# A change to a kernel

A Trainium2 kernel in Tile. Each change is traced through the code before it is run; then its result is given, and at the end why.

## The inputs

From the reference program:

~~~python
D_MODEL = 1024
BATCH = 1
SEQ = 256
DEPTH = 2
N_EVEN = (DEPTH + 1) // 2
N_ODD = DEPTH // 2
N_VRES = max(N_EVEN - 1, 0)
MIX_HALF = D_MODEL // 2
RW_WIDTH = MIX_HALF
RW_HEAD_DIM = 64
RW_HEADS = RW_WIDTH // RW_HEAD_DIM
RW_DECAY_RANK = 64
RW_ICLR_RANK = 64
RW_GATE_RANK = 128
RW_VRES_RANK = 32
RW_SHIFT_COLS = 3 * RW_WIDTH + RW_DECAY_RANK + RW_ICLR_RANK + RW_GATE_RANK
RW_SPLITS = (RW_WIDTH, 2 * RW_WIDTH, 3 * RW_WIDTH, 3 * RW_WIDTH + RW_DECAY_RANK,
             3 * RW_WIDTH + RW_DECAY_RANK + RW_ICLR_RANK)
RW_LN_EPS = 64e-5
POOL_WIDTH = MIX_HALF
POOL_WINDOWS = (2, 4, 8, 16)
POOL_GROUPS = len(POOL_WINDOWS)
POOL_GROUP_DIM = POOL_WIDTH // POOL_GROUPS
EVEN_IN = RW_SHIFT_COLS + POOL_WIDTH
EVEN_MIX = RW_WIDTH + POOL_WIDTH
DA_WIDTH = MIX_HALF
DA_HEAD_DIM = 64
DA_VALUE_DIM = 2 * DA_HEAD_DIM
DA_HEADS = DA_WIDTH // DA_VALUE_DIM
DA_QK_COLS = DA_HEADS * 2 * DA_HEAD_DIM
ROPE_THETA = 10000.0
Q_BLOCK = 128
SUBLN_EPS = 1e-5
S5_WIDTH = MIX_HALF
def setup_inputs(seed=0):
    out = dict(first_inputs(seed))
    for name, value in second_inputs(seed + 1).items():
        if name != "x":
            out[name + "_2"] = value
    return out
def setup_inputs(seed=0):
    import zlib
    import numpy as np
    out = dict(_drawn_inputs(seed))
    spreads = {}
    factors = {'rw_a0': 2.94,
     'rw_ln_g': 3.434,
     'rw_ln_b': 2.908,
     'da_q_norm': 4.146,
     'da_k_norm': 6.255,
     'da_lam_q1': 3.899,
     'da_lam_k1': 5.083,
     'da_subln': 4.423,
     's5_a_re': 64.0,
     's5_a_im': 24.928,
     's5_log_step': 23.016,
     's5_b_re': 25.064,
     's5_b_im': 30.112,
     's5_c_re': 25.528,
     's5_c_im': 28.512,
     'moe_b_group': 3.385,
     'moe_b_expert': 3.596,
     'conv_b_2': 3.132,
     'd_skip_2': 6.34,
     'ssd_norm_w_2': 4.168,
     'norm_ffn_w_2': 2.98,
     'final_norm_w_2': 8.259}
    for name, (base, spread) in spreads.items():
        noise = np.random.default_rng([zlib.crc32(name.encode()), seed]).standard_normal(out[name].shape)
        drawn = base * np.exp(spread * noise) if base else spread * noise
        out[name] = jnp.asarray(drawn.astype(out[name].dtype))
    for name, factor in factors.items():
        out[name] = (out[name] * factor).astype(out[name].dtype)
    return out
~~~

## The kernel

This version passes the check below. Parts that the changes do not touch are left out, as marked.

~~~python
import math
from contextlib import ExitStack
import numpy as np
import concourse.bass as bass
import concourse.tile as tile
from concourse import mybir
from concourse._compat import with_exitstack
F32 = mybir.dt.float32
F32R = mybir.dt.float32r
I32 = mybir.dt.int32
AF = mybir.ActivationFunctionType
OP = mybir.AluOpType
AX = mybir.AxisListType
T = 256
D = 1024
P = 128
NK = D // P
KT = 2
SLOTS = 32
GROUP = 4
# ... lines 21 to 28 left out
OPLAN = {
    "a": "xsxsxsxsxssxstsxsxsxsts", "h0": "x", "h1": "x", "h2": "s", "h3": "s", "h4": "", "h5": "s", "h6": "",
# ... lines 31 to 40 left out
def _parts(x):
    out = []
    for bits in (10, 12, 24):
        e = math.floor(math.log2(abs(x)))
        step = 2.0 ** (e - bits + 1)
        v = math.floor(x / step) * step
# ... lines 47 to 63 left out
class Stream:
# ... lines 65 to 71 left out
    def step(self, n=1):
        for _ in range(2 * n - (self.mid is not None)):
            self.half()
# ... lines 75 to 102 left out
    def through(self, n):
        while self.done < len(self.at) and self.at[self.done][0] < n:
            self.step()
class Model:
    def __init__(self, ctx, tc, I, out, taps=None):
# ... lines 108 to 120 left out
        self.nsplit, self.on_pool = 0, 0
# ... lines 122 to 170 left out
    def s(self, tag, shape, dt=F32):
        n = int(np.prod(shape[1:])) * 4
        cls, bufs = SM_CLASS.get(tag) or (("s4", 5) if n > 2048 else ("s2", 6) if n > 1024 else ("s1", 9) if n > 256 else ("s0", 15))
        return self.sm.tile(list(shape), dt, tag=cls, name=self.name(tag), bufs=bufs)
# ... lines 175 to 185 left out
    def columns(self, name, vecs):
# ... lines 187 to 189 left out
        rows = self.s("vrows", [P, P])
        r = 0
        for _, ap, off, n in vecs:
            self.dma(rows[r:r + n // P], rows_of(ap, off, n // P))
            r += n // P
        pt = self.psum("mm")
        nc.tensor.transpose(pt[:, :total], rows[:total], self.ident[:total, :total])
# ... lines 197 to 209 left out
    def load_split(self, w, row0, nrow, col0, ncol, steps, first=False):
        nc, raw = self.nc, []
        def load(i):
# ... lines 213 to 218 left out
            def split():
# ... lines 220 to 225 left out
                eng = nc.gpsimd if after in (0, 1) or self.on_pool and self.nsplit % self.on_pool == 0 else nc.vector
                eng.tensor_tensor(lo, src, hi.bitcast(F32), op=OP.subtract)
# ... lines 228 to 230 left out
    def split(self, hi, lo, src):
        self.nc.scalar.activation(hi, src, AF.Copy)
        self.nc.vector.tensor_tensor(lo, src, hi.bitcast(F32), op=OP.subtract)
# ... lines 234 to 245 left out
        nb, st = ncol // P, {}
# ... lines 247 to 264 left out
        st = {}
# ... lines 266 to 296 left out
    def norm_t(self, gain, warm=0):
# ... lines 298 to 309 left out
        for k in range(NK):
# ... lines 311 to 314 left out
            nc.vector.scalar_tensor_tensor(lo, src, g, hi.bitcast(F32), op0=OP.mult, op1=OP.subtract)
# ... lines 316 to 342 left out
    def turner(self, cc, gain, xT):
        banks = {}
        def turn(t, half):
# ... lines 346 to 353 left out
            for j in range(4 * t):
# ... lines 355 to 357 left out
                self.nc.vector.scalar_tensor_tensor(lo, src, g, hi.bitcast(F32), op0=OP.mult, op1=OP.subtract)
# ... lines 359 to 361 left out
    def scales(self):
        rr = [self.rstd(t) for t in range(2)]
        pr = self.psum("sml")
        for t in range(2):
            self.nc.tensor.matmul(pr[:, t * P:(t + 1) * P], rr[t].to_broadcast([P, P]), self.ident, start=t == 0, stop=t == 1)
# ... lines 367 to 369 left out
    def moe_ahead(self, l):
# ... lines 371 to 376 left out
        nc.vector.tensor_tensor(wr, wr, gcol.unsqueeze(2).to_broadcast([P, NK, 36]), op=OP.mult)
# ... lines 378 to 404 left out
    def moe(self, l, ahead=None, middle=None, after=None):
        nc, I, tc = self.nc, self.I, self.tc
        V, G, A, E = nc.vector, nc.gpsimd, nc.scalar, nc.tensor
# ... lines 408 to 417 left out
        tc.keep_in_program_order(A.activation(h_hi[0], xg[0], AF.Copy, scale=rr[0]))
        A.activation(xg[0], xg[0], AF.Copy, scale=rr[0])
        G.tensor_tensor(h_lo[0], xg[0], h_hi[0].bitcast(F32), op=OP.subtract)
        A.activation(h_hi[1], xg[1], AF.Copy, scale=rr[1])
        def low(j0):
            js = slice(j0, j0 + 4)
            tc.keep_in_program_order(V.scalar_tensor_tensor(h_lo[1][:, js], xg[1][:, js], rr[1], h_hi[1][:, js].bitcast(F32), op0=OP.mult, op1=OP.subtract))
# ... lines 425 to 427 left out
        def top(v, n):
# ... lines 429 to 436 left out
            V.tensor_tensor(oh, c, mi.unsqueeze(2).to_broadcast([P, 2, n]), op=OP.is_equal)
# ... lines 438 to 441 left out
        V.tensor_tensor(el, lg[:, :, 4:36].rearrange("p t (g e) -> p t g e", g=4),
                        goh.unsqueeze(3).to_broadcast([P, 2, 4, 8]), op=OP.mult)
# ... lines 444 to 446 left out
        mine, other = es.unsqueeze(3).to_broadcast([P, 2, 8, 8]), es.unsqueeze(2).to_broadcast([P, 2, 8, 8])
        V.tensor_tensor(eq, other, mine, op=OP.is_equal)
        V.tensor_tensor(cmp[:, :, :, 0:8], other, mine, op=OP.is_gt)
        V.tensor_tensor(cmp[:, :, :, 8:16], eq, self.earlier.unsqueeze(1).to_broadcast([P, 2, 8, 8]), op=OP.mult)
        rank = self.s("rank", [P, 2, 8])
        V.tensor_reduce(rank, cmp, axis=AX.X, op=OP.add)
        both = self.s("both", [P, 2, 8])
        V.tensor_scalar(both, rank, 1.5, None, op0=OP.is_lt)
        def by_expert(dst, src):
            V.tensor_tensor(dst.rearrange("p t (g e) -> p t g e", g=4), src.unsqueeze(2).to_broadcast([P, 2, 4, 8]),
                            goh.unsqueeze(3).to_broadcast([P, 2, 4, 8]), op=OP.mult)
# ... lines 458 to 461 left out
        before = self.masks[:, 2, :]
# ... lines 463 to 468 left out
        V.tensor_tensor(ge, lg[:, :, 0:4], gm.unsqueeze(2).to_broadcast([P, 2, 4]), op=OP.subtract)
        oh1, oh2, e2 = (self.s(n, [P, 2, 8]) for n in ("oh1", "oh2", "e2"))
        m1, m2 = self.s("m1", [P, 2]), self.s("m2", [P, 2])
        V.tensor_scalar(oh1, rank, 0.5, None, op0=OP.is_lt)
        V.tensor_tensor(oh2, both, oh1, op=OP.subtract)
        V.tensor_reduce(m1, es, axis=AX.X, op=OP.max)
        V.tensor_tensor(e2, es, oh2, op=OP.mult)
        V.tensor_reduce(m2, e2, axis=AX.X, op=OP.add)
        ex = self.s("ex", [P, 2])
        V.tensor_tensor(ex, m2, m1, op=OP.subtract)
        A.activation(ge, ge, AF.Exp)
        A.activation(ex, ex, AF.Exp)
        gate = self.s("gate", [P, 2, 32])
        def gates():
# ... lines 483 to 490 left out
            V.tensor_tensor(oh1, oh1, w1.unsqueeze(2).to_broadcast([P, 2, 8]), op=OP.mult)
            V.tensor_tensor(oh2, oh2, w2.unsqueeze(2).to_broadcast([P, 2, 8]), op=OP.mult)
# ... lines 493 to 547 left out
    def expert_weights(self, l, g, tiles, last=False, between=None):
# ... lines 549 to 555 left out
        def loads():
            for to, name in ((wg, "moe_w_gate"), (wu, "moe_w_up")):
                for i in range(2):
                    to.append([load([P, 4, 512], I[name][l, e].rearrange("(p j) f -> p j f", j=NK)[:, i * 4:(i + 1) * 4, :]) for e in ee])
# ... lines 560 to 570 left out
    def expert_group(self, g, weights, h_hi, h_lo, pos, gate, meanwhile, last):
# ... lines 572 to 576 left out
        rows = [slice(a * SLOTS, (a + 1) * SLOTS) for a in range(GROUP)]
        oh = self.s("oh", [P, 2, GROUP, SLOTS], F32R)
        for t in range(2):
            nc.vector.tensor_tensor(oh[:, t], self.iota.unsqueeze(1).to_broadcast([P, GROUP, SLOTS]),
                                    pos[:, t, mine].unsqueeze(2).to_broadcast([P, GROUP, SLOTS]), op=OP.is_equal)
# ... lines 582 to 593 left out
        def every(out, w):
            for k in range(NK):
                for a, r in enumerate(rows):
# ... lines 597 to 625 left out
        def down(*cs):
            pys = [self.psum("mm") for _ in cs]
            for m in range(4):
                for c, py in zip(cs, pys):
                    for a, r in enumerate(rows):
                        nc.tensor.matmul(py[r, :], hid[:, m, r], wd(c, m, a), start=m == 0, stop=m == 3, tile_position=(0, a * SLOTS))
            for c, py in zip(cs, pys):
                sc = slice(c * 512, (c + 1) * 512)
                nc.scalar.activation(y_hi[:, sc], py, AF.Copy, scale=sg)
                nc.vector.scalar_tensor_tensor(y_lo[:, sc], py, sg, y_hi[:, sc].bitcast(F32), op0=OP.mult, op1=OP.subtract)
# ... lines 636 to 694 left out
    def even(self, then):
        nc, I = self.nc, self.I
        V, G, A, E = nc.vector, nc.gpsimd, nc.scalar, nc.tensor
        w_in = I["even_w_in"][0]
        cc = self.columns("even_nm", [("nm", I["norm_mix_g"], 0, D)])
        st = Stream(then=self.tick)
# ... lines 701 to 744 left out
        self.on_pool = int(PLAN["init"])
# ... lines 746 to 766 left out
        def pooling(*gs):
            if not pooled:
                pooled.extend(self.pairs(4))
            for g in gs:
# ... lines 771 to 780 left out
                V.scalar_tensor_tensor(d, s, 1.0 / win, u, op0=OP.mult, op1=OP.subtract)
                V.tensor_tensor(d[:, :win], s[:, :win], self.plw[:, :win], op=OP.mult)
                V.tensor_tensor(d[:, :win], d[:, :win], u[:, :win], op=OP.subtract)
# ... lines 784 to 787 left out
                V.scalar_tensor_tensor(lo, pp[:, :T], cc["ps"][:, g:g + 1], hi.bitcast(F32), op0=OP.mult, op1=OP.subtract)
        UV, MV = [], []
        def tokens(m):
# ... lines 791 to 794 left out
            G.memset(uv, 0.0)
# ... lines 796 to 815 left out
        def do(what):
            for w in what:
                if w == "s":
                    st.step()
# ... lines 820 to 823 left out
                elif w in "012":
                    self.on_pool = int(w)
# ... lines 826 to 837 left out
        for b in range(4):
            sq = self.s("sq", [P, T])
            A.activation(sq, kT[:, b, :], AF.Square, scale=cc["k_k"][:, b:b + 1])
            for t in range(2):
                E.matmul(pn[:, t * 8 + 2 * b:t * 8 + 2 * b + 2], sq[:, t * P:(t + 1) * P], self.headsel, start=b == 0 and t == 0,
# ... lines 843 to 845 left out
        G.tensor_tensor(rn, rn, self.mhalf, op=OP.pow)
# ... lines 847 to 859 left out
        for b in range(4):
# ... lines 861 to 863 left out
            A.activation(lw, pw[:, :T], AF.Sigmoid, bias=cc["w0"][:, b:b + 1])
            pa = self.psum("sml")
            E.matmul(pa[:, :T], w2a2[64:128, b * P:(b + 1) * P], low[64:128, 0, :], start=True, stop=True)
            A.activation(aT[:, b, :], pa[:, :T], AF.Sigmoid, bias=cc["a0"][:, b:b + 1])
# ... lines 868 to 870 left out
        A.activation(en, logc, AF.Exp, scale=math.exp(-0.5))
        A.activation(ep, logc, AF.Exp, scale=-math.exp(-0.5))
# ... lines 873 to 876 left out
        for b in range(4):
            A.activation(k2[:, b, :], aT[:, b, :], AF.Identity, scale=cc["k_a"][:, b:b + 1], bias=cc["oka"][:, b:b + 1])
# ... lines 879 to 900 left out
        for c in range(4):
            m, q = divmod(c, 2)
            sc = self.u4([P, 2, 4, P], "sc")
            for hh in range(2):
# ... lines 905 to 910 left out
                V.tensor_tensor(sc[:, hh], p.rearrange("p (b s) -> p b s", b=4), self.chm.unsqueeze(1).to_broadcast([P, 4, P]), op=OP.mult)
# ... lines 912 to 922 left out
        for c in range(3):
# ... lines 924 to 926 left out
            eng["bp"].tensor_tensor(bp, flat(BK[m][:, :, q]), pc[:, :, c:c + 1].to_broadcast([P, 4, P]), op=OP.mult)
# ... lines 928 to 947 left out
        for m in range(2):
# ... lines 949 to 951 left out
            for q in range(2):
                r = slice(64 * q, 64 * q + 64)
                eng["lm"].tensor_tensor(XT[m][r], SC[2 * m + q][r, :, 0:64], self.lvl[r, 0:64].unsqueeze(1).to_broadcast([64, 8, 64]), op=OP.mult)
            eng["xe"].tensor_tensor(XT[m], XT[m], self.eye2.unsqueeze(1).to_broadcast([P, 8, 64]), op=OP.add)
# ... lines 956 to 958 left out
        for i in range(1, 6):
            do(PLAN["lv%d" % i])
            Q = []
            for m in range(2):
                pq = each(lambda q: SC[2 * m + q], X[m])
                Q.append(self.s("Q", [P, 8, 64]))
                V.tensor_tensor(Q[m], pq, self.lvl[:, i * 64:(i + 1) * 64].unsqueeze(1).to_broadcast([P, 8, 64]), op=OP.mult)
# ... lines 966 to 986 left out
        def headnorm(m):
# ... lines 988 to 992 left out
            sq = self.s("ycsq", [P, 4, P])
            A.activation(sq, yc, AF.Square)
            yield
            pn = self.psum("sml")
            for b in range(4):
                E.matmul(pn[:, 2 * b:2 * b + 2], sq[:, b, :], self.headsel, start=b == 0, stop=b == 3, skip_group_check=True)
            rv = self.s("rv", [P, 8])
            V.tensor_scalar(rv, pn[:, :8], 1.0 / 64, 64e-5, op0=OP.mult, op1=OP.add)
            G.tensor_tensor(rv, rv, self.mhalf[:, :8], op=OP.pow)
# ... lines 1002 to 1011 left out
        for c in range(4):
# ... lines 1013 to 1028 left out
            if c < 3:
# ... lines 1030 to 1039 left out
                else:
                    sp = self.s("Sp", [P, 4, 2, 64])
                    eng["sp"].tensor_tensor(sp, S, pc[:, :, c:c + 1].unsqueeze(3).to_broadcast([P, 4, 2, 64]), op=OP.mult)
# ... lines 1043 to 1045 left out
            for b in range(4):
                for hh in range(2):
                    rows = slice(64 * hh, 64 * hh + 64)
                    E.matmul(py[rows, b * 64:(b + 1) * 64], UV[m][:, q, 4 * hh + b, :], SC[c][:, 4 * hh + b, 64:128],
# ... lines 1050 to 1065 left out
    def odd_consts(self):
        nc, I, c = self.nc, self.I, self.cons
        cc = {}
        cc.update(self.columns("odd", [("nm", I["norm_mix_g"], D, D), ("are", I["s5_a_re"], 0, 2048), ("aim", I["s5_a_im"], 0, 2048),
                                       ("step", I["s5_log_step"], 0, 2048), ("d", I["s5_d"], 0, 512)]))
# ... lines 1071 to 1090 left out
        nc.scalar.activation(ls, ls, AF.Exp)
        nlam = cc["nlam"] = c.tile([P, 1], F32, tag="nlam", name="nlam")
        nc.vector.scalar_tensor_tensor(nlam, ls[:, 1:2], -lam_init, ls[:, 0:1], op0=OP.add, op1=OP.subtract)
# ... lines 1094 to 1113 left out
    def s5_prep(self, cc):
        nc, I = self.nc, self.I
        N = 16
        V = nc.vector
# ... lines 1118 to 1121 left out
        nc.scalar.activation(dt, cc["step"], AF.Exp)
        E, th = t_("E"), t_("th")
        V.tensor_tensor(E, are, dt, op=OP.mult)
        V.tensor_tensor(th, aim, dt, op=OP.mult)
        rho = self.cons.tile([P, N], F32, tag="s5rho", name="s5rho")
        nc.scalar.activation(rho, E, AF.Exp)
# ... lines 1128 to 1131 left out
        V.scalar_tensor_tensor(em1, em1, 2.0, den, op0=OP.mult, op1=OP.mult)
# ... lines 1133 to 1136 left out
        V.tensor_tensor(nr, em1, cs, op=OP.mult)
        V.scalar_tensor_tensor(nr, h, -2.0, nr, op0=OP.mult, op1=OP.add)
        V.tensor_tensor(ni, rho, sn, op=OP.mult)
        yield
        m2, x1 = t_("m2"), t_("x1")
        V.tensor_tensor(m2, are, are, op=OP.mult)
        V.tensor_tensor(x1, aim, aim, op=OP.mult)
        V.tensor_tensor(m2, m2, x1, op=OP.add)
        V.reciprocal(m2, m2)
        cr, ci = t_("cr"), t_("ci")
        V.tensor_tensor(cr, nr, are, op=OP.mult)
        V.tensor_tensor(x1, ni, aim, op=OP.mult)
        V.tensor_tensor(cr, cr, x1, op=OP.add)
        V.tensor_tensor(cr, cr, m2, op=OP.mult)
        V.tensor_tensor(ci, ni, are, op=OP.mult)
        V.tensor_tensor(x1, nr, aim, op=OP.mult)
        V.tensor_tensor(ci, ci, x1, op=OP.subtract)
        V.tensor_tensor(ci, ci, m2, op=OP.mult)
        yield
        lr = t_("lr")
        V.tensor_tensor(lr, rho, cs, op=OP.mult)
        fr, fi = t_("fr"), t_("fi")
        V.tensor_tensor(fr, cr, lr, op=OP.mult)
        V.tensor_tensor(x1, ci, ni, op=OP.mult)
        V.tensor_tensor(fr, fr, x1, op=OP.subtract)
        V.tensor_tensor(fi, cr, ni, op=OP.mult)
        V.tensor_tensor(x1, ci, lr, op=OP.mult)
        V.tensor_tensor(fi, fi, x1, op=OP.add)
# ... lines 1165 to 1167 left out
        for i, nm in enumerate(("s5_c_re", "s5_c_im")):
# ... lines 1169 to 1171 left out
            V.tensor_tensor(cd, cl.unsqueeze(2).to_broadcast([P, 4, 2, 64]),
                            self.s5m.rearrange("p (a q) -> p a q", a=2).unsqueeze(1).to_broadcast([P, 4, 2, 64]), op=OP.mult)
# ... lines 1174 to 1184 left out
        over = lambda v: v.unsqueeze(2).to_broadcast([P, N, 32])
# ... lines 1186 to 1196 left out
        bc = lambda v: v.unsqueeze(2).to_broadcast([P, N, 16])
        Z = []
        for l, (gr, gi) in enumerate(((cr, ci), (fr, fi))):
            for i, (u, w, op) in enumerate((((bre, gr), (bim, gi), OP.subtract), ((bim, gr), (bre, gi), OP.add))):
# ... lines 1201 to 1205 left out
                for a in range(2):
                    rows = slice(a * 64, a * 64 + 64)
                    V.tensor_tensor(z[rows, :, a, :], p1[rows], p2[rows], op=op)
# ... lines 1209 to 1213 left out
                if l == 0 and i == 1:
                    pg = self.psum("sml")
                    for n in range(N):
                        b, rows = n // 4, slice(n % 4 * 32, n % 4 * 32 + 32)
                        for j in range(2):
                            nc.tensor.matmul(pg[rows, b * 32:(b + 1) * 32], Z[j][:, n].rearrange("p a c -> p (a c)"), CT[2 * j][:, b, rows],
# ... lines 1220 to 1226 left out
        for k in range(7):
            c0, s0 = pw[-1]
            c1, s1 = pwt[:, k, 0], pwt[:, k, 1]
# ... lines 1230 to 1232 left out
            V.tensor_tensor(c1, a, b, op=OP.subtract)
            V.scalar_tensor_tensor(s1, c0, 2.0, s0, op0=OP.mult, op1=OP.mult)
            pw.append((c1, s1))
        def double(tc_, ts_, k, of, m):
            n = 1 << k
            ck, sk = (of(v).unsqueeze(len(m) + 1).to_broadcast([P, *m, n]) for v in pw[k + 1])
            for dst, u, w, op in ((tc_, ck, sk, OP.subtract), (ts_, sk, ck, OP.add)):
# ... lines 1240 to 1262 left out
    def odd(self, cc, xT, then):
        nc, I = self.nc, self.I
        V, G, A, E = nc.vector, nc.gpsimd, nc.scalar, nc.tensor
        w_in = I["odd_w_in"][0]
        st = Stream(then=self.tick)
# ... lines 1268 to 1271 left out
        def rotate(which):
            def evac(t, ps):
                p3 = ps.rearrange("p (g d) -> p g d", g=8)
                sq = self.s("qsq", [P, 64])
                ss = self.s("qss", [P, 8])
                for g in range(8):
                    A.activation(sq, p3[:, g, :], AF.Square, scale=sc[0][t], accum_out=ss[:, g:g + 1])
# ... lines 1279 to 1282 left out
                bc = lambda v: v.unsqueeze(1).to_broadcast([P, 8, v.shape[-1]])
# ... lines 1284 to 1288 left out
                G.tensor_tensor(a, a, r.unsqueeze(2).to_broadcast([P, 8, 64]), op=OP.mult)
# ... lines 1290 to 1323 left out
        st.step(3)
# ... lines 1325 to 1327 left out
        def do(what):
            for w in what:
                if w == "s":
                    st.step()
# ... lines 1332 to 1339 left out
                else:
                    self.on_pool = int(w)
# ... lines 1342 to 1345 left out
        def scores(qb, h):
# ... lines 1347 to 1356 left out
            for m in range(2):
                A.activation(sc[:, m, :], pq[:, m, :n], AF.Exp, scale=0.125, bias=mx[:, m:m + 1], accum_out=sm[:, m:m + 1])
# ... lines 1359 to 1376 left out
        def weigh(qb, h, aT):
# ... lines 1378 to 1388 left out
            sq = self.s("at_q", [P, P])
            for h in range(4):
                A.activation(sq, po[:, h * P:(h + 1) * P], AF.Square, accum_out=ss[:, h:h + 1])
# ... lines 1392 to 1397 left out
        def attended(qb, o):
# ... lines 1399 to 1404 left out
            for h, (hi, lo) in enumerate(ahl):
                ph = pt[:, h * P:(h + 1) * P]
                A.activation(hi[:, cols], ph, AF.Copy)
                V.tensor_tensor(lo[:, cols], ph, hi[:, cols].bitcast(F32), op=OP.subtract)
# ... lines 1409 to 1422 left out
        self.on_pool = 0
        st.fetch()
        self.ahead = then()
        attended(1, o)
        st.through(n_out)
        yield
    def s5_steps(self, cc, uT, zT, zf):
        nc = self.nc
        V, G, A, E = nc.vector, nc.gpsimd, nc.scalar, nc.tensor
        keep = self.tc.keep_in_program_order
        py = [None] * 4
        live = {}
        def turn(n):
            bp, i = divmod(n, 4)
            rows = slice(32 * i, 32 * i + 32)
            cs, sn = (cc["tabs"][2 * bp + i // 2][:, j, :, i % 2].unsqueeze(2).to_broadcast([P, 2, 2, P]) for j in range(2))
            pb = self.psum("sml")
            for b in range(2):
                for c in range(2):
                    o = pb[:, (b * 2 + c) * P:(b * 2 + c + 1) * P]
                    for l in range(2):
                        E.matmul(o, cc["BT"][l][rows, 2 * bp + b, c, :], uT[rows, 2 * bp + b, 1 - l], start=b == 0 and c == 0 and l == 0,
                                 stop=b == 1 and c == 1 and l == 1, skip_group_check=True)
            p4 = pb.rearrange("p (b c t) -> p b c t", b=2, c=2)
            ad = self.s("s5_ad", [P, 2, 2, 2, P])
            a, d = ad[:, 0], ad[:, 1]
            V.tensor_tensor(a, p4, cs, op=OP.mult)
            V.tensor_tensor(d, p4, sn, op=OP.mult)
            G.tensor_tensor(a[:, :, 0], a[:, :, 0], d[:, :, 1], op=OP.add)
            G.tensor_tensor(a[:, :, 1], a[:, :, 1], d[:, :, 0], op=OP.subtract)
            live[n] = a, d, cs, sn
        def scan(n):
            a, d, cs, sn = live[n]
            z = self.s("s5_zz", [P, 2, 2, P])
            for b in range(2):
                m = 4 * (n // 4 * 2 + b) + n % 4
                rho = cc["rho"][:, m:m + 1].to_broadcast([P, P])
                for c in range(2):
                    keep(V.tensor_tensor_scan(z[:, b, c], rho, a[:, b, c], 0.0, op0=OP.mult, op1=OP.add))
            V.tensor_tensor(a, z, cs, op=OP.mult)
            G.tensor_tensor(d, z, sn, op=OP.mult)
        def project(n):
            bp, i = divmod(n, 4)
            zc, zs = live.pop(n)[:2]
            if i == 0:
                py[bp] = self.psum("mm")
            q = 32 * i
            rows = slice(q, q + 32)
            for b in range(2):
                bb, o = 2 * bp + b, py[bp][rows, b * T:(b + 1) * T]
                ins = E.matmul(o[:, 0:P], cc["CB"][rows, bb, :], uT[rows, bb, 0], start=b == 0, stop=False, skip_group_check=True,
                               tile_position=(q, q))
                if b == 0:
                    keep(ins)
                for j, (k, src) in enumerate(((0, zc[:, b, 0]), (1, zs[:, b, 1]), (2, zs[:, b, 0]), (2, zc[:, b, 1]))):
                    E.matmul(o[:, P:T], cc["CT"][k][:, bb, rows], src, start=False, stop=False, skip_group_check=True,
                             tile_position=(0, q))
                    E.matmul(o[:, 1:P], cc["CT"][3 + k][:, bb, rows], src[:, :P - 1], start=False, stop=b == 1 and j == 3,
                             skip_group_check=True, tile_position=(0, q))
            if i == 3:
                for b in range(2):
                    bb = 2 * bp + b
                    y = self.s("s5_y", [P, T])
                    V.scalar_tensor_tensor(y.rearrange("p (t e) -> p e t", e=2), uT[:, bb], cc["d"][:, bb:bb + 1],
                                           py[bp][:, b * T:(b + 1) * T].rearrange("p (e t) -> p e t", e=2), op0=OP.mult, op1=OP.add)
                    z = self.s("s5_g%d" % bb, [P, T])
                    A.activation(z, y, AF.Gelu_apprx_tanh)
                    self.split(*zT[bb], z)
                    zf.append(z)
        for n in range(10):
            if n < 8:
                turn(n)
            if 0 <= n - 1 < 8:
                scan(n - 1)
            if n >= 2:
                project(n - 2)
            yield
    def row_bcast(self, out, cols):
        for t in range(2):
            self.nc.tensor.matmul(out[:, t * P:(t + 1) * P], cols[:, t:t + 1].to_broadcast([P, P]), self.ident,
                                  start=t == 0, stop=t == 1)
    def inv_rms(self, yT, n, eps):
        nc = self.nc
        sq = self.s("ir_q", [P, 4, T])
        nc.scalar.activation(sq, yT, AF.Square)
        nc.gpsimd.tensor_tensor(sq[:, 0:2], sq[:, 0:2], sq[:, 2:4], op=OP.add)
        s1 = self.s("ir_s", [P, T])
        nc.gpsimd.tensor_tensor(s1, sq[:, 0], sq[:, 1], op=OP.add)
        yield
        pq = self.psum("sml")
        for t in range(2):
            ins = nc.tensor.matmul(pq[:, t:t + 1], s1[:, t * P:(t + 1) * P], self.ones[:, :1], start=t == 0, stop=t == 1)
            if t == 0:
                self.tc.keep_in_program_order(ins)
        r = self.s("ir_r", [P, 2])
        self.rsqrt(r, pq[:, :2], 1.0 / (4 * P), eps, [P, 2])
        yield
        pr = self.psum("sml")
        self.row_bcast(pr, r)
        rb = self.s("ir_b", [P, T])
        nc.scalar.activation(rb, pr[:, :T], AF.Copy)
        yield rb
    def second(self, cc, xT):
        st = Stream(then=self.tick)
        todo = [(f, l, n + str(l)) for l in range(2) for f, n in ((self.hybrid, "nm"), (self.ffn, "nf"))]
        stage = self.hybrid(0, cc, st, xT, lambda: cc.update(self.second_consts()))
        next(stage)
        yield st
        self.begin()
        for i, (f, l, gain) in enumerate(todo):
            self.feeder = None
            if i < 3:
                f, l, gain = todo[i + 1]
                xT = []
                after = f(l, cc, st, xT)
                next(after)
                self.feeder = self.turner(cc, gain, xT)
            for _ in stage:
                pass
            stage = after
            self.tap(("hm%d", "ff%d")[i % 2] % (i // 2), self.x)
        yield
    def hybrid(self, l, cc, st, xT, consts=lambda: None):
        nc, I = self.nc, self.I
        V, G, A, E = nc.vector, nc.gpsimd, nc.scalar, nc.tensor
        keep = self.tc.keep_in_program_order
        w_in = I["w_in_2"][l]
        QK, RV = 1024, 2048
        sca, rot, xn = [], [], []
        proj = lambda col0, evac: st.add(*self.item_t(w_in, col0, lambda: xT if col0 < 2 * QK else xn, evac, first=False))
        qk = [], []
        def rotate(which, s0):
            blocks = {}
            def evac(m, ps):
                blocks[m] = ps
                if m % 2 == 0:
                    return
                if s0 == 0 and m == 1:
                    qk[which].extend(self.blocks(8))
                t1, t2 = blocks[m - 1], ps
                b, dst = s0 * 4 + m - 1, qk[which]
                ta, tb = self.s("ro_a", [P, T]), self.s("ro_b", [P, T])
                V.tensor_tensor(ta, t1, rot[0], op=OP.mult)
                V.tensor_tensor(tb, t2, rot[1], op=OP.mult)
                G.tensor_tensor(dst[b], ta, tb, op=OP.subtract)
                tcx, td = self.s("ro_c", [P, T]), self.s("ro_d", [P, T])
                V.tensor_tensor(tcx, t1, rot[1], op=OP.mult)
                V.tensor_tensor(td, t2, rot[0], op=OP.mult)
                G.tensor_tensor(dst[b + 1], tcx, td, op=OP.add)
            return evac
        for which in range(2):
            for s0 in range(2):
                proj(which * QK + s0 * 512, rotate(which, s0))
        qT, kT = qk
        v = {}
        def values_evac(s0):
            def evac(t, ps):
                if s0 % 2 == 0:
                    v[t, s0 // 2] = self.u4([P, 1024], "v%d" % (s0 // 2))
                A.activation(v[t, s0 // 2][:, (s0 % 2) * 512:(s0 % 2 + 1) * 512], ps, AF.Copy, scale=sca[0][t])
            return evac
        for s0 in range(4):
            n_v = st.add(*self.item_n(w_in, 2 * QK + s0 * 512, lambda: xT, values_evac(s0)))
        yr = []
        ret = {}
        def gated(h):
            def evac(m, ps):
                if m == 0:
                    yr.extend(self.pairs(4))
                yT, r = ret[h]
                g = self.s("gsil", [P, T])
                A.activation(g, ps, AF.Silu)
                f = self.s("yf", [P, T])
                G.tensor_tensor(g, g, r, op=OP.mult)
# ... lines 1597 to 1609 left out
        def conv(b, dst, key):
            def evac(m, ps):
# ... lines 1612 to 1615 left out
                A.activation(acc, ps, AF.Identity, scale=cw[3][:, b + m:b + m + 1], bias=cc["cb%d" % l][:, b + m:b + m + 1])
# ... lines 1617 to 1622 left out
        for s0 in range(2):
# ... lines 1624 to 1640 left out
        for s0 in range(4):
            n_gate = proj(11296 + s0 * 512, gate(s0))
        mg = []
        def merge(s0):
            def evac(m, ps):
# ... lines 1646 to 1650 left out
                G.tensor_tensor(f2, o_ret[b], gs[0][b], op=OP.mult)
                G.tensor_tensor(f3, f, f2, op=OP.add)
                self.split(*mg[b], f3)
            return evac
        for s0 in range(2):
            st.add(*self.item_t(I["ssd_out_2"][l], s0 * 512, lambda: ys, merge(s0)))
        for s0 in range(2):
# ... lines 1658 to 1663 left out
                    keep(ins)
            for kb in range(2):
                E.matmul(pc[:, T:T + P], kT[2 * h + kb][:, P:T], qT[2 * h + kb][:, P:T], start=kb == 0, stop=kb == 1)
            sc = self.s("sc", [P, 384])
            V.tensor_tensor(sc[:, :T], pc[:, :T], self.retm[:, h, :], op=OP.mult)
            V.tensor_tensor(sc[:, T:], pc[:, T:384], self.retm[:, h, :P], op=OP.mult)
            return sc
        def values(h, sc):
            yT = self.s("yT", [P, 4, T])
            for b0 in range(0, 4, 2):
                py = self.psum("sml")
                for b in (b0, b0 + 1):
                    c0 = (h % 2) * 512 + b * P
                    o = (b - b0) * T
                    ins = E.matmul(py[:, o:o + T], v[0, h // 2][:, c0:c0 + P], sc[:, :T], start=b == b0, stop=False, skip_group_check=True)
                    if b == 0:
                        keep(ins)
                    E.matmul(py[:, o + P:o + T], v[1, h // 2][:, c0:c0 + P], sc[:, T:], start=False, stop=b != b0, skip_group_check=True)
                V.tensor_copy(yT[:, b0:b0 + 2, :], py.rearrange("p (a t) -> p a t", a=2))
            return yT
        yield
        dt = self.ssd_dt(l, cc, xT, sca)
        next(dt)
        st.step(3)
        consts()
        sca += self.scales()
        turned = self.s("turned", [P, 2, T])
        for i, v_ in enumerate((self.cosT, self.sinT)):
            V.tensor_tensor(turned[:, i], v_, sca[1], op=OP.mult)
            rot.append(turned[:, i])
        xn += self.pairs(NK)
        for k in range(NK):
            f = self.s("xn", [P, T])
            hi, lo = (v_.bitcast(F32) for v_ in xT[k])
            G.tensor_tensor(f, hi, lo, op=OP.add)
            G.tensor_tensor(f, f, sca[1], op=OP.mult)
            self.split(*xn[k], f)
            st.step()
        st.through(n_v - 1)
        dtp = next(dt)
        sc = scores(0)
        st.step(2)
        def head(h):
            yT = values(h, sc)
            ir = self.inv_rms(yT, 4, 1e-6)
            next(ir)
            return yT, ir
        new = head(0)
        st.through(n_v)
        sc = scores(1)
        sums, rows, tj = next(dt)
        for h in range(4):
            yT, ir = new
            next(ir)
            st.step()
            if h < 3:
                new = head(h + 1)
            st.step()
            ret[h] = yT, next(ir)
            if h < 2:
                sc = scores(h + 2)
            st.step(2)
        st.through(n_ret)
        bT, cT = bc
        def masked(g):
            pc = self.psum("sml")
            keep(E.matmul(pc[:, :T], bT[:, g, 0:P], cT[:, g, :], start=True, stop=True))
            E.matmul(pc[:, T:T + P], bT[:, g, P:T], cT[:, g, P:T], start=True, stop=True)
            cb = self.s("cbm", [P, 384])
            V.tensor_tensor(cb[:, :P], pc[:, :P], tri, op=OP.mult)
            V.tensor_copy(cb[:, P:T], pc[:, P:T])
            V.tensor_tensor(cb[:, T:], pc[:, T:384], tri, op=OP.mult)
            return cb
        def decays(g, q, cb, s1):
            h0 = g * 8 + q * 4
            s0 = self.s("S0", [P, 4, T])
            banks = [self.psum("sml") for _ in range(2)]
            along = [banks[j // 2][:, j % 2 * T:(j % 2 + 1) * T] for j in range(4)]
            for j in range(4):
                ins = E.matmul(along[j], self.heads[0:64, h0 + j:h0 + j + 1].to_broadcast([64, P]), rows, start=j % 2 == 0, stop=j % 2 == 1)
# ... lines 1744 to 1757 stand in the diff
            for t in range(2):
                px = self.psum("sml")
                for b in range(4):
                    ins = E.transpose(px[:, b * P:(b + 1) * P], xs[:, b, t * P:(t + 1) * P], self.ident)
                    if t == 0 and b == 0:
                        keep(ins)
                V.tensor_tensor(xdt[:, t, :].rearrange("p (h c) -> p h c", h=8),
                                px.rearrange("p (h c) -> p h c", h=8),
                                dtp[:, t, g * 8:(g + 1) * 8].unsqueeze(2).to_broadcast([P, 8, 64]), op=OP.mult)
            return xdt
        def scan(g, q, s0, s1, xdt, xs, ysT):
            py = self.psum("sml")
            for j in range(4):
                hh = q * 4 + j
                rows = slice((j % 2) * 64, (j % 2) * 64 + 64)
                o = (j // 2) * T
                ins = E.matmul(py[rows, o:o + T], xdt[:, 0, hh * 64:hh * 64 + 64], s0[:, j, :], start=j < 2, stop=False, skip_group_check=True)
                if j == 0:
                    keep(ins)
                E.matmul(py[rows, o + P:o + T], xdt[:, 1, hh * 64:hh * 64 + 64], s1[:, q, j, :], start=False, stop=j >= 2, skip_group_check=True)
            for b in range(2):
                bb = q * 2 + b
                V.scalar_tensor_tensor(ysT[:, bb, :], xs[:, bb, :], cc["dsk%d" % l][:, g * 4 + bb:g * 4 + bb + 1],
                                       py[:, b * T:(b + 1) * T], op0=OP.mult, op1=OP.add)
        def prepare(g):
            s1 = self.u4([P, 2, 4, P], "ys%d" % g)
            cb = masked(g)
            d = [decays(g, q, cb, s1) for q in range(2)]
            next(d[0])
            yield
            s0 = [next(d[0])]
            next(d[1])
            yield
            s0.append(next(d[1]))
            yield s0, s1
        self.on_pool = 2
        pre = prepare(0)
        st.step()
        next(pre)
        st.step()
        next(pre)
        st.step()
        s0, s1 = next(pre)
        st.step()
        def finish(g, ysT, ir):
            next(ir)
            st.step()
            r = next(ir)
            ys.extend(self.pairs(4))
            for m in range(4):
                f = self.s("yf", [P, T])
                V.scalar_tensor_tensor(f, ysT[:, m, :], cc["sn%d" % l][:, 4 * g + m:4 * g + m + 1], r, op0=OP.mult, op1=OP.mult)
                self.split(*ys[4 * g + m], f)
            st.step()
        last = None
        for g in range(4):
            st.step()
            if last:
                finish(*last)
            else:
                st.step(2)
            st.step()
            xs = xss[g]
            xdt = tokens(g, xs)
            ysT = self.u4([P, 4, T], "ys%d" % g)
            st.step()
            scan(g, 0, s0[0], s1, xdt, xs, ysT)
            if g < 3:
                pre = prepare(g + 1)
                next(pre)
            st.step()
            scan(g, 1, s0[1], s1, xdt, xs, ysT)
            if g < 3:
                next(pre)
            st.step()
            V.tensor_tensor(ysT, ysT, zss[g], op=OP.mult)
            ir = self.inv_rms(ysT, 4, 1e-6)
            next(ir)
            if g < 3:
                s0, s1 = next(pre)
            st.step()
            last = g, ysT, ir
        st.step()
        finish(*last)
        self.on_pool = 0
        st.through(n_out)
    def ssd_dt(self, l, cc, xT, sc):
        nc, I = self.nc, self.I
        V, A, E = nc.vector, nc.scalar, nc.tensor
        raw = self.s("dt_w", [P, NK, 32])
        nc.sync.dma_start(raw, slab(I["w_in_2"][l], 0, NK, 11264, 32))
        hi, lo = self.s("dt_h", [P, NK, 32], F32R), self.s("dt_l", [P, NK, 32], F32R)
        self.split(hi, lo, raw)
        yield
        pd = self.psum("sml")
        for k in range(NK):
            self.mm3(pd[0:32, :T], (hi[:, k], lo[:, k]), xT[k], start=k == 0, stop=k == NK - 1, pin=k == 0)
        dT = self.s("dt_t", [P, T])
        A.activation(dT[0:32], pd[0:32, :T], AF.Copy)
        pt = self.psum("sml")
        for t in range(2):
            E.matmul(pt[:, t * 32:(t + 1) * 32], dT[0:32, t * P:(t + 1) * P], self.ident[0:32, 0:32], start=t == 0, stop=t == 1)
        n = [P, 2, 32]
        z = self.s("dt_z", n)
        for t in range(2):
            V.scalar_tensor_tensor(z[:, t], pt[:, t * 32:(t + 1) * 32], sc[0][t], cc["dtb%d" % l], op0=OP.mult, op1=OP.add)
        e = self.s("dt_e", n)
        V.tensor_scalar(e, z, -1.0, None, op0=OP.mult)
        V.tensor_tensor(e, e, z, op=OP.min)
        A.activation(e, e, AF.Exp)
        V.tensor_scalar(z, z, 0.0, None, op0=OP.max)
        dtp = self.s("dtp", n)
        self.log1p_add(dtp, e, z, n)
        la = self.s("la", n)
        V.tensor_tensor(la, dtp, cc["a%d" % l].unsqueeze(1).to_broadcast(n), op=OP.mult)
        yield dtp
        pt = self.psum("sml")
        E.matmul(pt[:, :64], self.masks[:, 0, :], la.rearrange("p c h -> p (c h)"), start=True, stop=True, skip_group_check=True)
        E.matmul(pt[:, 64:96], self.masks[:, 1, :], la[:, 0, :], start=False, stop=True, skip_group_check=True)
        sums = self.s("la_sums", [P, 2, 2, 32])
        for i in range(2):
            V.tensor_copy(sums[:, :, i], pt[:, :64].rearrange("p (c h) -> p c h", c=2))
        tj = self.s("tj", [P, 32])
        V.tensor_copy(tj, pt[:, 64:96])
        pr = self.psum("sml")
        for c in range(2):
            E.transpose(pr[0:64, c * P:(c + 1) * P], sums[:, c].rearrange("p i h -> p (i h)"), self.ident)
        rows = self.s("la_rows", [P, T], F32R)
        high = self.s("la_high", [P, T], F32R)
# ... lines 1887 to 1893 stand in the diff
        nc.vector.tensor_scalar(s, e, 2.0, None, op0=OP.add)
        nc.vector.reciprocal(s, s)
        nc.vector.tensor_tensor(s, s, e, op=OP.mult)
        s2 = self.s("lp_s2", n)
        nc.vector.tensor_tensor(s2, s, s, op=OP.mult)
        acc = self.s("lp_a", n)
        nc.vector.tensor_scalar(acc, s2, 1.0 / 17, 1.0 / 15, op0=OP.mult, op1=OP.add)
        for d in (13, 11, 9, 7, 5, 3, 1):
            nc.vector.tensor_tensor(acc, acc, s2, op=OP.mult)
            nc.vector.tensor_scalar(acc, acc, 1.0 / d, None, op0=OP.add)
        nc.vector.tensor_tensor(acc, acc, s, op=OP.mult)
        nc.vector.scalar_tensor_tensor(out, acc, 2.0, add, op0=OP.mult, op1=OP.add)
    def ffn(self, l, cc, st, xT):
        nc, I = self.nc, self.I
        FB = 22
        sc, hid, sil = [], [], {}
        w, wd = I["w_gate_up_2"][l], I["w_down_2"][l]
        def gate(s0):
            def evac(m, ps):
                if m == 0:
                    sil[s0] = self.s("yT", [P, 4, T])
                u = self.s("us", [P, T])
                nc.vector.tensor_tensor(u, ps, sc[1], op=OP.mult)
                nc.scalar.activation(sil[s0][:, m, :], u, AF.Silu)
                nc.gpsimd.tensor_tensor(sil[s0][:, m, :], sil[s0][:, m, :], sc[1], op=OP.mult)
            return evac
        def up(s0, n):
            def evac(m, ps):
                if m == 0:
                    hid.extend(self.pairs(n // P))
                f = self.s("yf", [P, T])
                nc.vector.tensor_tensor(f, sil[s0][:, m, :], ps, op=OP.mult)
                self.split(*hid[s0 // P + m], f)
            return evac
        for s0 in range(0, FB * P, 512):
            n = min(512, FB * P - s0)
            st.add(*self.item_t(w, s0, lambda: xT, gate(s0), n))
            st.add(*self.item_t(w, FB * P + s0, lambda: xT, up(s0, n), n))
        for s0 in range(2):
            last = st.add(*self.item_n(wd, s0 * 512, lambda: hid, self.add_x(s0 * 512)))
        yield
        st.step(3)
        sc += self.scales()
        st.through(last)
    def second_consts(self):
        nc, I, c = self.nc, self.I, self.cons
        rot = self.const("rot", [P, 2, T], tag="ropet")
        self.cosT, self.sinT = rot[:, 0], rot[:, 1]
        self.packed("b2", B2_CONSTS)
        self.retm = self.retm.rearrange("p (h t) -> p h t", h=4)
        self.heads = c.tile([P, 32], F32R, tag="late", name="heads")
        for i in range(2):
            nc.scalar.activation(self.heads[32 * i:32 * i + 32], self.ident[32 * i:32 * i + 32, 32 * i:32 * i + 32], AF.Copy)
        cc = {}
        vecs = []
        for l in range(2):
            vecs += [("nm%d" % l, I["norm_mix_w_2"], l * D, D)] * l + [("nf%d" % l, I["norm_ffn_w_2"], l * D, D),
                     ("sn%d" % l, I["ssd_norm_w_2"], l * 2048, 2048), ("cb%d" % l, I["conv_b_2"], l * 3072, 3072)]
        cc.update(self.columns("b2", vecs))
        for l in range(2):
            got = self.columns("cw%d" % l, [("%d" % i, I["conv_w_2"], (l * 4 + i) * 3072, 3072) for i in range(4)])
            cc["cw%d" % l] = [got["%d" % i] for i in range(4)]
            par = c.tile([P, 3, 32], F32, tag="b2par%d" % l, name="b2par%d" % l)
            for i, nm in enumerate(("dt_bias_2", "a_log_2", "d_skip_2")):
                nc.sync.dma_start(par[:, i, :], bcast(I[nm], l * 32, 32))
            nc.scalar.activation(par[:, 1, :], par[:, 1, :], AF.Exp)
            nc.vector.tensor_scalar(par[:, 1, :], par[:, 1, :], -1.0, None, op0=OP.mult)
            dsk = c.tile([P, 16], F32, tag="dsk%d" % l, name="dsk%d" % l)
            nc.vector.tensor_copy(dsk[0:64], par[0:64, 2, 0:32:2])
            nc.vector.tensor_copy(dsk[64:128], par[64:128, 2, 1:32:2])
            cc["dtb%d" % l], cc["a%d" % l], cc["dsk%d" % l] = par[:, 0, :], par[:, 1, :], dsk
        return cc
    def final(self, cc):
        nc = self.nc
        fin = self.s("fin", [P, D])
        nc.sync.dma_start(fin, bcast(self.I["final_norm_w_2"], 0, D))
        o = self.out.rearrange("b (t p) d -> (b p) t d", p=P)
        half = [slice(0, 512), slice(512, D)]
        y = [self.s("fy", [P, D]) for _ in range(2)]
        for t in range(2):
# ... lines 1974 to 1992 left out
def tile_model(ctx, tc, I, out, stages=("even", "moe0", "odd", "moe1", "b2"), taps=None):
    m = Model(ctx, tc, I, out, taps)
    m.start()
    co, cb = {}, {}
# ... lines 1997 to 2003 left out
    def b2_prep():
        cb.update(m.columns("b2_nm", [("nm0", m.I["norm_mix_w_2"], 0, D)]))
        prepared(m.second(cb, xT), m.turner(cb, "nm0", xT))
        yield
    def prepared(stage, turner):
        st = next(stage)
# ... lines 2010 to 2017 left out
    xT, after = [], []
# ... lines 2019 to 2029 left out
    xT, after = [], []
# ... lines 2031 to 2033 left out
    if "b2" in stages:
        run("moe1" not in stages and b2_prep())
        m.final(cb)
# ... lines 2037 to 2105 left out
~~~

## The check

Each version is built for the chip and then run in the instruction-level simulator with its race detector on. The run must end, and the outputs must be finite and agree with the reference within bounds. A version can fail by a data race, a semaphore race, a deadlock, NaN or inf, wrong values, a read of memory that it has not written, or a refusal by the build. The simulator fills memory that was never written with NaN and refuses most reads of bytes that still belong to an earlier tile. Tile gives a tile its slot at its first write; tiles of one tag take their slots in the order in which the code first writes them, while other ready work may be reordered; a deadlock over slots is found when the kernel is built. The race detector takes semaphore waits and drains, with what follows from them, as order. Queue order serves between TensorE's matmuls and transposes, except in the row-tile case below; on another engine it does not order a compute instruction's write after an earlier compute instruction's read, whatever the distance. It also counts as data races, when nothing orders them, two engines on one PSUM bank and 32-partition quadrant, reads included; two matmuls from different row tiles of one tiling mode into one bank and quadrant; and two Pool instructions in which different Q7 cores both read or both write the same 16 partitions, the cores being counted from each operand's start partition. A wait on an engine's compute instruction covers its earlier compute instructions. Most reads of SBUF or PSUM bytes last written under another tensor's name are refused, padding included.

## Change 1, to the kernel above

~~~diff
--- before.py
+++ after.py
@@ -1744,14 +1744,12 @@
                 if j == 0:
                     keep(ins)
             for j in range(4):
-                A.activation(s0[:, j, P:T], along[j][:, P:T], AF.Exp, bias=tj[:, h0 + j:h0 + j + 1])
-                for c, to in ((0, s0[:, j, 0:P]), (1, s1[:, q, j])):
-                    V.tensor_scalar(to, along[j][:, c * P:(c + 1) * P], sums[:, c, h0 + j:h0 + j + 1], 0.0, op0=OP.subtract, op1=OP.min)
+                h = h0 + j
+                for to, c, by in ((s0[:, j, 0:P], 0, sums[:, 0, h:h + 1]), (s0[:, j, P:T], 1, tj[:, h:h + 1]), (s1[:, q, j], 1, sums[:, 1, h:h + 1])):
+                    A.activation(to, along[j][:, c * P:(c + 1) * P], AF.Exp, bias=by)
             yield
-            A.activation(s0[:, :, 0:P], s0[:, :, 0:P], AF.Exp)
-            A.activation(s1[:, q], s1[:, q], AF.Exp)
-            V.tensor_tensor(s0, s0, cb[:, :T].unsqueeze(1).to_broadcast([P, 4, T]), op=OP.mult)
-            G.tensor_tensor(s1[:, q], s1[:, q], cb[:, T:].unsqueeze(1).to_broadcast([P, 4, P]), op=OP.mult)
+            V.scalar_tensor_tensor(s0, s0, 1.0, cb[:, :T].unsqueeze(1).to_broadcast([P, 4, T]), op0=OP.min, op1=OP.mult)
+            V.scalar_tensor_tensor(s1[:, q], s1[:, q], 1.0, cb[:, T:].unsqueeze(1).to_broadcast([P, 4, P]), op0=OP.min, op1=OP.mult)
             yield s0
         def tokens(g, xs):
             xdt = self.s("xdt", [P, 2, 512])
@@ -1887,7 +1885,9 @@
         A.activation(rows[0:32], pr[0:32, :T], AF.Copy)
         A.activation(high[32:64], pr[32:64, :T], AF.Copy)
         V.tensor_tensor(rows[32:64], pr[32:64, :T], high[32:64].bitcast(F32), op=OP.subtract)
-        yield sums[:, :, 0], rows[0:64], tj
+        less = self.s("la_less", [P, 2, 32])
+        V.tensor_scalar(less, sums[:, :, 0], -1.0, None, op0=OP.mult)
+        yield less, rows[0:64], tj
     def log1p_add(self, out, e, add, n):
         nc = self.nc
         s = self.s("lp_s", n)
~~~

### Trace

1. The diff, hunk by hunk.
 - Hunk 1a, in `decays`: twelve `A.activation(..., AF.Exp, bias=by)` per call replace four ACT Exp and eight VectorE subtract/min instructions. Buffers touched: the two "sml" banks behind `along`, `s0` [P,4,256], `s1[:, q]` [P,4,128], `sums`, `tj`.
 - Hunk 1b, after the first `yield`: two in-place Exp go, and the two multiplies by `cb` become VectorE `scalar_tensor_tensor` with min 1.0 first. The `s1` multiply moves from Pool to VectorE.
 - Hunk 2, in `ssd_dt`: a new tile `la_less` [P,2,32] holds the negated `sums[:, :, 0]` and is yielded in its place.

2. Algebra of the inner loop. Before: `s0[:, j, 0:P]` was exp(min(along − sums0, 0)), `s1` was exp(min(along − sums1, 0)), and `s0[:, j, P:T]` was exp(along + tj). After: `by` is `sums[:, 0, h:h+1]`, which is now −sums0, then `tj`, then −sums1. The ACTIVATE computes func(scale·in + bias), so the three arguments are along − sums0, along + tj and along − sums1. The sign is flipped exactly once, by `V.tensor_scalar(less, sums[:, :, 0], -1.0, ...)`. min(exp(v), 1) equals exp(min(v, 0)), so the values agree apart from rounding. The signs close.

3. Indices. For g=0, q=0, j=0: h=0, `along[0]` is bank 0 columns 0:256. For j=1: bank 0 columns 256:512. For g=1, q=1, j=2: h=14, bank 1 columns 0:256. Last, g=3, q=1, j=3: h=31, so `31:32` is within the 32 columns of `less` and `tj`. Column c=0 reads 0:128 and c=1 reads 128:256. The three targets per j cover `s0[:, j, 0:128]`, `s0[:, j, 128:256]` and `s1[:, q, j]`, so all four j fill all of `s0` and `s1[:, q]` before the products. Nothing is left unwritten.

4. Does another reader of the yielded `sums` now get a wrong sign? `sums, rows, tj = next(dt)` binds it in `hybrid`. The printed users are in `decays`. `scan`, `tokens` and `finish` do not read it. Inside `ssd_dt`, the transposes of `sums[:, c]` read the full tile, not `less`. This closes on those lines.

5. Who writes `less` before use? The VectorE negation writes all 64 columns before the yield. `sums[:, :, i]` is filled for i=0 and 1 by `V.tensor_copy`. The in-order read after write on VectorE needs a semaphore, since the Trainium skill warns that DRAIN does not make a same-engine read-after-write safe; these are ordinary Tile tiles outside any critical section, so dependencies are tracked. ACT's bias reads are cross-engine and tracked too.

6. Slot for `less`. 2·32·4 = 256 bytes, and `n > 256` is false, so unless SM_CLASS names it the class is "s0" with 15 slots. It lives until the last `decays` at g=3. `dtp` (256 bytes) and `tj` (128 bytes) have the same kind of long life; whether SM_CLASS moves them is in a line left out. The temporaries `dt_z`, `dt_e`, `la`, `lp_s`, `lp_s2`, `lp_a` are all finished by this point, and `ir_r` is short-lived. Slots come from a free pool, so one long holder removes one slot of 15, leaving room for one `ir_r` per norm and its temporaries. `la_sums` is released earlier than before. No cycle appears in the printed lines.

7. PSUM. Before, ACT and VectorE both read the `along` banks; now ACT alone does. The matmul writes are followed by ACT reads through a tracked dependency. The bank release depends on ACT only, and ACT needs nothing from later PE work. No bank collision is added.

8. Legality. ACT reads fp32 PSUM with a [P,1] SBUF bias and writes fp32 SBUF. VectorE `scalar_tensor_tensor` takes `s0` and the broadcast `cb[:, :T].unsqueeze(1).to_broadcast([P, 4, T])`, both SBUF and [P,4,256], with an immediate 1.0. The second has [P,4,128] on both sides. All start at partition 0, so the quadrant hazard does not arise. In-place elementwise at equal addresses is safe.

9. The move of the `s1` product from Pool to VectorE. Its consumers are the matmuls in `scan` reading `s1[:, q, j, :]`, across engines and tracked. `cb` is written by VectorE in `masked`; this read is tracked also. For q=0 and q=1 the halves of `s1` are disjoint.

10. Range. Is Exp safe before the clamp? `la` is `dtp` times −exp(a_log), hence negative, and `along` is its running sum. For a column t earlier than row s in one chunk, along − sums is positive, up to the decay total of 128 tokens. Above about 88.7 the fp32 exponential is +inf. That needs a mean |la| of about 0.69, which softplus of a value near zero already gives. The drawing of `dt_bias_2` and `a_log_2` is left out, so the size is not fixed here.

11. What an inf there does. The new instruction takes min with 1.0 first: min(inf, 1) = 1. Then it multiplies by `cb`, where `V.tensor_tensor(cb[:, :P], pc[:, :P], tri, op=OP.mult)` has put 0 for the masked positions, and `cb[:, T:]` likewise. 1·0 = 0. No inf·0 is formed, because min comes first as `op0`. The unmasked `cb[:, P:T]` meets exp(along + tj), an exponent at or below 0 up to rounding. The outputs stay finite. A simulator stop on an intermediate inf stored in `s0` or `s1` would still be a failure, and that is not settled by printed lines.

12. Accuracy. For valid pairs the exponent is the same fp32 difference, rounded once in ACT's fused affine. The extra min only trims values a rounding above 1. No shift toward a bound.

13. Weighing. Signs, indices, slots, banks and operands close. The riskiest new access is the unclamped Exp into `s0[:, j, 0:P]` and `s1[:, q, j]`; it is closed for the outputs by `op0=OP.min` ahead of the multiply by a zeroed `cb`. The remaining danger is an inf counted on the way. The forecast is a pass, with the intermediate inf as the main alternative.

Verdict before the run: it passes the check (chance of passing: 57 in 100).

### Result

The version produced NaN or inf.

~~~text
NonfiniteError: dt.float32@ps_sml_1846_10682_set:[[512, 128], [1, 128]]_acted has 92 nonfinite elements, 0.5615234375%
~~~

## Trying a fix

Steps 10 and 11 found this. `ps_sml_1846_10682_set` is an `along` bank, `[[512, 128], [1, 128]]` one 128-column block, and `_acted` its value after Exp: 92 of 16384 elements, 0.5615234375%, overflow before `op0=OP.min` runs. The bound must precede Exp on the two causal blocks.

~~~diff
--- before.py
+++ after.py
@@ -1744,8 +1744,15 @@
                 if j == 0:
                     keep(ins)
+            for i in range(2):
+                two = slice(2 * i, 2 * i + 2)
+                pair = banks[i].rearrange("p (j t) -> p j t", j=2)
+                for to, c in ((s0[:, two, 0:P], 0), (s1[:, q, two], 1)):
+                    V.scalar_tensor_tensor(to, sums[:, c, h0 + 2 * i:h0 + 2 * i + 2].unsqueeze(2).to_broadcast([P, 2, P]), -1.0,
+                                           pair[:, :, c * P:(c + 1) * P], op0=OP.mult, op1=OP.min)
             for j in range(4):
                 h = h0 + j
-                for to, c, by in ((s0[:, j, 0:P], 0, sums[:, 0, h:h + 1]), (s0[:, j, P:T], 1, tj[:, h:h + 1]), (s1[:, q, j], 1, sums[:, 1, h:h + 1])):
-                    A.activation(to, along[j][:, c * P:(c + 1) * P], AF.Exp, bias=by)
+                for to, src, by in ((s0[:, j, 0:P], s0[:, j, 0:P], sums[:, 0, h:h + 1]), (s0[:, j, P:T], along[j][:, P:T], tj[:, h:h + 1]),
+                                    (s1[:, q, j], s1[:, q, j], sums[:, 1, h:h + 1])):
+                    A.activation(to, src, AF.Exp, bias=by)
             yield
             V.scalar_tensor_tensor(s0, s0, 1.0, cb[:, :T].unsqueeze(1).to_broadcast([P, 4, T]), op0=OP.min, op1=OP.mult)
~~~

`less` times -1.0 is exactly the old sum, so each causal block becomes min(along, sum), and Exp with bias `less` gets at most 0. The `tj` block was unclamped in the passing kernel. The subtraction stays in the bias. No tile is added. VectorE and ACT again share the `along` banks, which Tile serialises, and one PSUM input per VectorE instruction is legal. A changed schedule or an operand refusal is the smaller remaining risk. Chance of passing: 87 in 100.

The patched version passed the check.

The pass bears out the placement of the bound: once both causal blocks are clamped before Exp, nothing nonfinite is reported. It does not show the result on a chip, where the patched version was not run. This is a cure, since the overflow is not formed. Given up is part of the change: each `decays` call keeps its twelve biased ACTIVATEs but gets four VectorE instructions back, where the change had removed eight.

## Why change 1 failed

The deciding rule comes from the check's list and the message: a NaN or inf that an ACTIVATE returns fails a version even in an intermediate result, so the value that Exp returns must be finite before any later instruction repairs it. In the passing kernel, `V.tensor_scalar(..., 0.0, op0=OP.subtract, op1=OP.min)` came first on these pieces, so Exp saw at most 0.

On a chip the later min(inf, 1) should give 1, then `cb` masks it, so likely only the checker objects. Not run.

The trace in hindsight. Steps 11 and 13 went wrong in the weighing. Step 10 derived the overflow, and step 11 showed that `op0=OP.min` keeps the outputs finite. Step 11 then called a stop on an intermediate inf "not settled by printed lines", and step 13 ranked it below a pass. The check lists "NaN or inf" as a failure without limiting it to the outputs, which should have weighed more. The removed `op1=OP.min` was a further sign: it stood before Exp on just the two pieces whose exponent can be well above 0, while the `tj` piece had none. Step 2's "the values agree apart from rounding" holds after the min, not for the stored intermediate.

A small correction to step 10: the widest pair in a 128-token chunk spans 127 terms, so the mean needed is about 0.70, not 0.69. The sign count of step 2, the indices of step 3 and the operand rules of step 8 hold: the patched version passes with the negated `less`, the twelve biased ACTIVATEs and both `scalar_tensor_tensor` products kept.

To carry over. When a clamp moves from before an Exp to after it, bound the Exp's argument over every element computed, masked ones included: algebra that restores the final value does not keep the intermediate finite, and this check rejects an inf on the way.
